# A change to a kernel

A Trainium2 kernel in Tile. Each change is traced through the code before it is run; then its result is given, and at the end why.

## The inputs

From the reference program:

~~~python
D_MODEL = 1024
BATCH = 1
SEQ = 256
DEPTH = 2
CHUNK = 64
Q_BLOCK = 128
NORM_EPS = 1e-6
NEG_INF = -1e30
N_EVEN = (DEPTH + 1) // 2
N_ODD = DEPTH // 2
RWKV_HEAD_DIM = 64
RWKV_WIDTH = D_MODEL // 2
RWKV_HEADS = RWKV_WIDTH // RWKV_HEAD_DIM
DECAY_LORA = 64
ICLR_LORA = 64
GATE_LORA = 160
RWKV_GN_EPS = 1e-5 * RWKV_HEAD_DIM
RWKV_SPLITS = (RWKV_WIDTH, 2 * RWKV_WIDTH, 3 * RWKV_WIDTH,
               3 * RWKV_WIDTH + DECAY_LORA, 3 * RWKV_WIDTH + DECAY_LORA + ICLR_LORA)
RWKV_COLS = 3 * RWKV_WIDTH + DECAY_LORA + ICLR_LORA + GATE_LORA
S5_WIDTH = D_MODEL - RWKV_WIDTH
S5_GROUP = 16
S5_GROUPS = S5_WIDTH // S5_GROUP
S5_STATE = 64
S5_DT_MIN = 1e-3
S5_DT_MAX = 1e-1
IN_COLS = RWKV_COLS + S5_WIDTH
MIX_WIDTH = RWKV_WIDTH + S5_WIDTH
DIFF_HEAD_DIM = 64
DIFF_V_DIM = 2 * DIFF_HEAD_DIM
DIFF_HEADS = D_MODEL // DIFF_V_DIM
DIFF_WIDTH = DIFF_HEADS * DIFF_V_DIM
MEM_LEN = 256
MEM_HEADS = 4
MEM_HEAD_DIM = D_MODEL // MEM_HEADS
D_FF = 2816
N_EXPERTS = 8
TOP_K = 2
def setup_inputs(seed=0):
    out = dict(first_inputs(seed))
    for name, value in second_inputs(seed + 1).items():
        if name != "x":
            out[name + "_2"] = value
    return out
def setup_inputs(seed=0):
    import zlib
    import numpy as np
    out = dict(_drawn_inputs(seed))
    spreads = {}
    factors = {'norm_xattn': 4.273,
     'norm_mem': 4.042,
     'xa_q_gain': 4.222,
     'xa_k_gain': 3.902,
     'rw_k_k': 8.0,
     's5_lam_re': 64.0,
     's5_b_glu': 2.932,
     'da_lam_q1': 4.105,
     'norm1_g_2': 5.443,
     'q_norm_g_2': 48.912,
     'k_norm_g_2': 44.296,
     'sg_norm_g_2': 64.0,
     'norm2_g_2': 21.605,
     'moe_b_router': 4.763,
     'sg_b_2': 8.0}
    for name, (base, spread) in spreads.items():
        noise = np.random.default_rng([zlib.crc32(name.encode()), seed]).standard_normal(out[name].shape)
        drawn = base * np.exp(spread * noise) if base else spread * noise
        out[name] = jnp.asarray(drawn.astype(out[name].dtype))
    for name, factor in factors.items():
        out[name] = (out[name] * factor).astype(out[name].dtype)
    return out
~~~

## The kernel

This version passes the check below. Parts that the changes do not touch are left out, as marked.

~~~python
import math
from contextlib import ExitStack
import numpy as np
import concourse.bass as bass
import concourse.tile as tile
from concourse import mybir
from concourse.masks import make_identity
F32 = mybir.dt.float32
F32R = mybir.dt.float32r
I32 = mybir.dt.int32
U32 = mybir.dt.uint32
AF = mybir.ActivationFunctionType
ALU = mybir.AluOpType
AX = mybir.AxisListType.X
PSUM = bass.MemoryType.PSUM
# ... lines 16 to 29 left out
XI, XP = 8, ('A', None)
# ... lines 31 to 33 left out
NE = 6
NP = 2
# ... lines 36 to 59 left out
def layout(I, phases):
    A = {}
    cols, off = [], {}
    def col(name, v):
        v = np.asarray(v, np.float32).reshape(-1, 128).T
        off[name] = (sum(c.shape[1] for c in cols), v.shape[1])
        cols.append(v)
    def dup(v):
        return np.concatenate([v, v])
    A["x"] = tok(I["x"][0])
    A["mem"] = tok(I["mem"][0])
    for l in range(2):
        for n in ("norm_mix", "norm_xattn", "norm_mem", "norm_ffn"):
            col(n + str(l), I[n][l])
        for n in ("xa_q_gain", "xa_k_gain"):
            col(n + str(l), I[n][l])
# ... lines 76 to 84 left out
    zb = {"WA": w[:, 1536:1664], "G0": w[:, 1664:1792], "G1": np.concatenate([w[:, 1792:1824], pad], 1),
          "Z": np.zeros((1024, 128), np.float32)}
    mu = I["rw_mu"][0]
    mub = {"WA": mu[1536:1664], "G0": mu[1664:1792], "G1": np.concatenate([mu[1792:], pad[0]])}
# ... lines 89 to 92 left out
        zb["u" + str(i)] = w[:, 1824 + i * 128:1824 + i * 128 + 128]
    A["w_z"] = s_tiles([zb[n] for n in ZB])
    col("mu", np.concatenate([mub[n] for n in ZB if n in mub]))
    for n in ("w0", "a0", "k_k", "k_a", "ln_w", "ln_b"):
        col("rw_" + n, I["rw_" + n][0])
    col("rw_r_k", I["rw_r_k"][0].reshape(512))
    A["wau"] = np.concatenate([I["rw_w_up"][0], I["rw_a_up"][0]], 0)
    A["gu0"] = np.ascontiguousarray(I["rw_g_up"][0, :128])
    A["gu1"] = np.ascontiguousarray(I["rw_g_up"][0, 128:])
    sx, tx = np.arange(64)[:, None], np.arange(64)[None, :]
# ... lines 103 to 109 stand in the diff
    A["rwc"] = np.concatenate([a.astype(np.float32) for a in rwc], 1)
    def gpl(a):
        return np.ascontiguousarray(a.reshape(16, 2, 64).transpose(1, 2, 0)).reshape(128, 16)
    s5 = [gpl(I["s5_lam_re"][0]), gpl(I["s5_lam_im"][0]),
          gpl(np.repeat(I["s5_log_dt"][0][:, None], 64, 1))]
    A["s5l"] = np.concatenate(s5, 1)
    def bd(a):
        o = np.zeros((2, 64, 16, 2, 16), np.float32)
        for i in range(2):
            o[i, :, :, i] = a.reshape(16, 2, 64, 16)[:, i].transpose(1, 0, 2)
        return o.reshape(128, 512)
    A["s5b"] = np.concatenate([bd(I["s5_b_re"][0]), bd(I["s5_b_im"][0])], 1)
    A["s5c"] = np.concatenate([bd(I["s5_c_re"][0].transpose(0, 2, 1)), bd(I["s5_c_im"][0].transpose(0, 2, 1))], 1)
    col("s5_d", I["s5_d"][0])
    col("s5_b_glu", I["s5_b_glu"][0])
# ... lines 125 to 128 left out
    col("da_q_gain", dup(I["da_q_gain"][0]))
    col("da_k_gain", dup(I["da_k_gain"][0]))
    col("da_sub_gain", I["da_sub_gain"][0])
    for n in ("q1", "k1", "q2", "k2"):
        col("lam_" + n, np.concatenate([I["da_lam_" + n][0], np.zeros(64, np.float32)]))
    q, k = np.arange(256)[:, None], np.arange(256)[None, :]
    d = np.where(k // 64 <= q // 64, -np.abs(q - k), NEG).astype(np.float32)
    A["dist"] = np.ascontiguousarray(np.concatenate([d[:128, :128], d[128:]], 1))
# ... lines 137 to 140 left out
    cs = np.concatenate([np.cos(ar), np.cos(ar), np.cos(ac), np.cos(ac)], 1)
    sn = np.concatenate([-np.sin(ar), np.sin(ar), -np.sin(ac), np.sin(ac)], 1)
    A["rope"] = np.concatenate([tok(cs), tok(sn)], 2).astype(np.float32)
    def swap(v):
        return v.reshape(2, 2, 16)[:, ::-1].reshape(64)
    for l in range(2):
        col("norm1_" + str(l), I["norm1_g_2"][l])
        col("norm2_" + str(l), I["norm2_g_2"][l])
        col("sg_b" + str(l), I["sg_b_2"][l])
        for i in range(3):
            col("conv%d_%d" % (l, i), I["conv_w_2"][l, i])
            col("fconv%d_%d" % (l, i), I["ffn_conv_w_2"][l, i])
        qg, kg = I["q_norm_g_2"][l], I["k_norm_g_2"][l]
        A["rows%d" % l] = np.ascontiguousarray(np.broadcast_to(
            np.concatenate([qg, swap(qg), kg, swap(kg), I["sg_norm_g_2"][l]]), (128, 512)))
# ... lines 156 to 162 left out
    for e in range(8):
        g, u = m_tiles(I["moe_w_gate"][0, e]), m_tiles(I["moe_w_up"][0, e])
        d = d_tiles(I["moe_w_down"][0, e])
        mt.append(np.concatenate([np.stack([a.reshape(7, 2, 128, 2048) for a in (g, u, d)], 1).reshape(42, 128, 2048)]))
    A["w_moe"] = np.concatenate(mt)
# ... lines 168 to 170 left out
    A["cols"] = np.ascontiguousarray(np.concatenate(cols, 1))
# ... lines 172 to 174 left out
def build(tc, dram, off, out, phases):
    nc = tc.nc
    ctx = ExitStack()
    cp = ctx.enter_context(tc.tile_pool(name="cp", bufs=1))
# ... lines 179 to 183 left out
    ps_i, pace, rounds, ready, nxt, rq, raw_i = 0, None, 0, None, None, None, -1
    V, S, G, T = nc.vector, nc.scalar, nc.gpsimd, nc.tensor
# ... lines 186 to 189 left out
    def psB(shape=(128, 512)):
        return pp.tile(list(shape), F32, tag="B", name="psB", bufs=2)
    def psC(shape=(128, 512)):
        return pp.tile(list(shape), F32, tag="C", name="psC", bufs=2)
# ... lines 194 to 200 left out
    def col(name, i=0):
        o, n = off[name]
        return cols[:, o + i:o + i + 1]
# ... lines 204 to 206 left out
    ident = cp.tile([128, 128], F32, name="ident")
    make_identity(nc, ident)
    np_ = ctx.enter_context(tc.tile_pool(name="np", bufs=1, side="right", reuse_waits="tile"))
    def wt(name, i):
# ... lines 211 to 216 left out
        for j in range(2):
            s = slice(j * 1024, j * 1024 + 1024)
# ... lines 219 to 225 left out
            if rawc == 1024:
                r = slice(0, 1024)
            hi = wp.tile([128, 1024], F32R, tag="whi", name="whi", bufs=nw)
            lo = wp.tile([128, 1024], F32R, tag="wlo", name="wlo", bufs=nw)
            S.copy(hi, raw[:, r])
            V.tensor_tensor(lo, raw[:, r], hi.bitcast(F32), op=ALU.subtract)
            h2.append((hi, lo))
        def cut(o, n):
            hi, lo = h2[o // 1024]
            return hi[:, o % 1024:o % 1024 + n], lo[:, o % 1024:o % 1024 + n]
        return cut
    def drive(*gens, bg=iter(()), slow=iter(()), every=1):
        nonlocal rounds
        gens = list(gens)
        while gens:
# ... lines 241 to 248 left out
            if pace is None:
                next(bg, None)
            else:
                with tc.issue_after(pace.ins):
                    next(bg, None)
    def every(g, n):
        while True:
            for _ in range(n):
                next(g, None)
            yield
    def every_n(g, n):
        i = 0
        for _ in g:
# ... lines 262 to 264 left out
    def idle(n):
        for _ in range(n):
            yield
    def chain(*fns):
        for f in fns:
            yield from f
    def mm3(ps, ah, al, bh, bl, st, sp):
        T.matmul(ps, ah, bh, start=st, stop=False)
        T.matmul(ps, ah, bl, start=False, stop=False)
        T.matmul(ps, al, bh, start=False, stop=sp)
    def rsqrt(x, n, eng=None, pool=None):
# ... lines 276 to 280 left out
        V.tensor_scalar(t.bitcast(I32), x.bitcast(I32), 1, None, op0=ALU.logical_shift_right)
        V.tensor_scalar(y.bitcast(I32), t.bitcast(I32), -1.0, 1597463007.0, op0=ALU.mult, op1=ALU.add)
        V.tensor_scalar(xm, x, -0.5, None, op0=ALU.mult)
        for _ in range(3):
# ... lines 285 to 292 left out
    def rms_fold(ss, n, count, eps, rm):
# ... lines 294 to 296 left out
        V.tensor_tensor(x, ss, r2[:, :, None].to_broadcast([128, 2, n]), op=ALU.mult)
        x2 = x.rearrange("p t n -> p (t n)")
        V.tensor_scalar(x2, x2, eps, None, op0=ALU.add)
# ... lines 300 to 303 left out
    def split(hi, lo, src, scale=None):
# ... lines 305 to 324 left out
    def norm_part(nm, x, n, t):
        hi, lo, ss, gain, tag = nm[:5]
        ts = slice(t * 128, t * 128 + 128)
        ps = psA((128, 4, 128), tag)
# ... lines 329 to 351 left out
    def norm_end(nm):
        hi, lo, ss, gain, tag = nm[:5]
# ... lines 354 to 376 left out
        ps = psC((128, 2, 128))
# ... lines 378 to 384 left out
        ps = [psA(tag=tag) for _ in range(2)]
# ... lines 386 to 435 left out
    def mem_kv(l, tag, st, xp=None):
# ... lines 437 to 450 left out
        def heads_T(c, kn, ks):
            for t in range(2):
                for a in range(2):
                    s = slice(a * 256, a * 256 + 256)
                    V.tensor_scalar(kn[t][:, s], kn[t][:, s], ks[t][:, a:a + 1], None, op0=ALU.mult)
                pt = psC((128, 4, 128))
                for b in range(4):
                    T.transpose(pt[:, b], kn[t][:, b * 128:(b + 1) * 128], ident)
                for b in range(2):
                    S.activation(kT[:, 4 * c + b:4 * c + 4:2, t * 128:t * 128 + 128], pt[:, b::2], AF.Copy,
                                 scale=gk[:, b:b + 1])
# ... lines 462 to 486 left out
    def open_kv(l):
        mem_ctx[l] = ExitStack()
        mem_pools[l] = mem_ctx[l].enter_context(
            tc.tile_pool(name="kv%d" % l, bufs=1, side="right", reuse_waits="tile"))
# ... lines 491 to 507 left out
    def xattn(l):
# ... lines 509 to 512 left out
        def attn(c):
# ... lines 514 to 527 left out
            pT = ap.tile([128, 2, 2, 256], F32, tag="pT", name="pT", bufs=2)
# ... lines 529 to 554 left out
            for b2 in range(2):
                po = psA((128, 2, 256), XP[c]) if XP[c] else psB((128, 2, 256))
# ... lines 557 to 567 left out
    def diff_attn():
# ... lines 569 to 573 left out
        G.tensor_scalar(dr, dist, 1.0, None, op0=ALU.mult)
# ... lines 575 to 627 left out
        def attn(c):
            qT, kT, v = qkvs[c]
            po = [psA((128, 4, 128), "A") for _ in range(2)]
            for i2 in range(2):
                pts = [psC((128, 3, 128)) for _ in range(2)]
                for t in range(2):
                    n = 128 * (t + 1)
                    sc = [psB((128, 2, 256)) for _ in range(2)]
                    for x in range(2):
# ... lines 637 to 639 left out
                        for a in range(2):
                            g = slice(64 * a, 64 * a + 64)
                            pm = T.matmul(sc[a][:, x, :n], qT[g, i, t * 128:t * 128 + 128], kT[g, i, :n],
# ... lines 643 to 659 left out
                    for x in range(2):
                        for m in range(t + 1):
                            pm = T.transpose(pts[x][:, t + m], p[:, 0, x, m * 128:(m + 1) * 128], ident)
                    yield pm
                for x in range(2):
                    i = 2 * i2 + x
                    at = ap.tile([128, 3, 128], F32, tag="at", name="at", bufs=2)
# ... lines 667 to 670 left out
                    pm = T.matmul(po[1][:, i], at[:, 2], v[:, 1, hs], start=False, stop=True)
# ... lines 672 to 683 left out
            for t in range(2):
# ... lines 685 to 687 left out
                for i in range(4):
                    pm = T.transpose(pt[:, i], on[:, i], ident)
# ... lines 690 to 692 left out
        def paced(g):
            nonlocal pace
            for pm in g:
                pace = None
                yield
        tags, qkvs = [None], {}
        for _ in qkv(0):
            pass
        tags[0] = "D"
        pace = None
# ... lines 703 to 708 left out
        pace = None
        drive(paced(attn(1)), bg=every(kv, R1))
        drive(kv)
        pace = None
# ... lines 713 to 716 left out
        S.activation(o, ps, AF.Copy, scale=w[1])
# ... lines 718 to 720 left out
    def block2(l):
# ... lines 722 to 752 left out
        for t in range(2):
            S.copy(qr[:, t], psq[t])
# ... lines 755 to 759 left out
        for b2 in range(2):
            pt = psC((128, 2, 2, 128))
            for a in range(2):
                for t in range(2):
                    b = 2 * b2 + a
                    T.transpose(pt[:, a, t], q[:, t, b * 128:(b + 1) * 128], ident)
            S.copy(qT[:, 2 * b2:2 * b2 + 2].rearrange("p a t -> p (a t)"), pt.rearrange("p a t c -> p (a t c)"))
        kr = ap.tile([128, 2, 128], F32, name="bkr")
# ... lines 768 to 770 left out
        for t in range(2):
            S.copy(kr[:, t], psk[t][:, :128])
            S.activation(v[:, t], psk[t][:, 128:256], AF.Copy, scale=rm[t])
            S.activation(su[:, t], psk[t][:, 256:], AF.Copy, scale=rm[t])
        r = head_norm([kr[:, t] for t in range(2)], rm, 2, 64)
        for t in range(2):
            rk = ap.tile([128, 2, 64], F32, tag="rk", name="rk", bufs=2)
            rotate(rk, kr[:, t], 1, t, 2)
            for g in range(2):
                S.activation(k[:, t, g], rk[:, g, None].to_broadcast([128, 2, 64]), AF.Copy, scale=r[t][:, g:g + 1])
        kT = ap.tile([128, 2, 256], F32, name="bkT")
        def attn():
            pt = psC((128, 2, 2, 128))
            for g in range(2):
                for t in range(2):
                    T.transpose(pt[:, g, t], k[:, t, g].rearrange("p d c -> p (d c)"), ident)
            S.copy(kT.rearrange("p g t -> p (g t)"), pt.rearrange("p g t c -> p (g t c)"))
            yield
            def soft(g, t):
                sc = [psB((128, 2, 256)) if t == 0 else psA((128, 2, 256), "D") for _ in range(2)]
                for b in range(2):
                    for x in range(2):
                        r = slice(64 * x, 64 * x + 64)
# ... lines 794 to 799 left out
                for x in range(2):
                    V.tensor_reduce(nm[:, x], sc[x], axis=AX, op=ALU.max, negate=True)
                    V.tensor_tensor(nb[:, x], nm[:, x], rr[:, x], op=ALU.mult)
                    for b in range(2):
                        S.activation(p[:, x, b], sc[x][:, b], AF.Exp, bias=nb[:, x, b:b + 1],
                                     scale=rr[:, x, b:b + 1], accum_out=sm[:, x, b:b + 1])
# ... lines 806 to 811 left out
            pTs = [ap.tile([128, 4, 2, 256], F32, tag="bpT", name="bpT", bufs=2) for _ in range(2)]
            def turn(g, t, p):
                for x in range(2):
                    pt = psC((128, 2, 2, 128))
                    for b in range(2):
                        for m in range(2):
                            T.transpose(pt[:, b, m], p[:, x, b, m * 128:(m + 1) * 128], ident)
                    V.tensor_copy(pTs[g][:, x::2, :, t * 128:(t + 1) * 128], pt)
                    yield
            def out(g):
                po = psB((128, 2, 256))
                for b in range(2):
                    for x in range(2):
                        for m in range(2):
                            T.matmul(po[64 * x:64 * x + 64, b], v[:, m, 64 * g:64 * g + 64], pTs[g][:, 2 * b + x, m],
                                     start=m == 0, stop=m == 1)
                s = slice(2 * g, 2 * g + 2)
                split(mh[:, s].rearrange("p a t -> p (a t)"), ml[:, s].rearrange("p a t -> p (a t)"),
                      po.rearrange("p a t -> p (a t)"))
            pend = []
            for u in [(g, t) for g in range(2) for t in range(2)] + [None, None]:
# ... lines 833 to 835 left out
                if len(pend) > 1 or not u and pend:
                    e = pend.pop(0)
                    yield from turn(*e)
# ... lines 839 to 841 left out
        def rest():
# ... lines 843 to 846 left out
            for t in range(2):
                S.copy(vr[:, t], pss[t][:, :256])
                S.activation(cb[:, t], pss[t][:, 256:], AF.Copy, scale=rm[t])
# ... lines 850 to 854 left out
            for t in range(2):
                S.activation(cx[:, t], psx[t][:, 256:], AF.Copy, scale=rm[t])
                V.scalar_tensor_tensor(cx[:, t], psx[t][:, :256], rm[t], cx[:, t], op0=ALU.mult, op1=ALU.mult)
            go = ap.tile([128, 2, 256], F32, name="bgo")
            pg = psC((128, 2, 4, 64))
# ... lines 860 to 862 left out
            for t in range(2):
                V.tensor_tensor(go[:, t].rearrange("p (a b) -> p a b", a=4), pg[:, t],
                                colr("sg_b%d" % l)[:, :, None].to_broadcast([128, 4, 64]), op=ALU.add)
                V.tensor_tensor(go[:, t], go[:, t], su[:, t], op=ALU.mult)
            yield
            pt = psC((128, 2, 2, 128))
            for b in range(2):
                for t in range(2):
                    T.transpose(pt[:, b, t], go[:, t, b * 128:(b + 1) * 128], ident)
# ... lines 872 to 874 left out
            for b in range(2):
                pt = psC((128, 2, 2, 128))
                for t in range(2):
                    T.transpose(pt[:, 0, t], cx[:, t, b * 128:(b + 1) * 128], ident)
                    T.transpose(pt[:, 1, t], cb[:, t, b * 128:(b + 1) * 128], ident)
# ... lines 880 to 887 left out
    def mix0():
        nonlocal junk_at
        with tc.tile_pool(name="z", bufs=1, reuse_waits="tile") as zp:
# ... lines 891 to 905 left out
            with tc.tile_pool(name="rw", bufs=1, reuse_waits="tile") as rp:
# ... lines 907 to 912 left out
                with tc.tile_pool(name="s5prep", bufs=1, reuse_waits="tile") as sp:
                    s5c = s5_prep(zp, sp)
                def s5():
                    zx.close()
                    sp = s5x.enter_context(tc.tile_pool(name="s5", bufs=1, side="right", reuse_waits="tile"))
                    yield from s5_table(sp, s5c)
                    yield from s5_main(sp, s5c, yab, uT)
                rwkv(rp, zpair, yab, uT, rrow, s5())
                s5x.close()
            with tc.tile_pool(name="mo", bufs=1, reuse_waits="tile") as sp:
# ... lines 923 to 930 left out
    def rwkv(rp, zpair, ya, uT, rrow, s5g):
        def load(name, n, rows=128):
            t = rp.tile([rows, n], F32, name=name)
            S.dma_start(t, dram(name))
            return t
        rwc = load("rwc", 962)
        wau, gu0, gu1 = load("wau", 512), load("gu0", 512), load("gu1", 512, 32)
        mAR, lm, eye = rwc[:, :128], rwc[:, 128:512], rwc[:, 512:576]
        smask, hsel, hblk = rwc[:, 576:832], rwc[:, 832:834], rwc[:, 834:962]
        om = rp.tile([128, 15], F32, name="om")
        V.tensor_scalar(om, colr("mu"), -1.0, 1.0, op0=ALU.mult, op1=ALU.add)
        oka = rp.tile([128, 4], F32, name="oka")
        V.tensor_scalar(oka, colr("rw_k_a"), -1.0, 1.0, op0=ALU.mult, op1=ALU.add)
        hw0 = rp.tile([128, 8], F32, name="hw0")
# ... lines 945 to 950 stand in the diff
            return lm[:, j * 64:(j + 1) * 64][:, None, :].to_broadcast([128, 4, 64])
        def e(name, shape=(128, 256)):
            return rp.tile(list(shape), F32, tag="e", name=name, bufs=NE)
        def t2(name, shape, n=2):
            return mp.tile(list(shape), F32, tag=name, name=name, bufs=n)
        def t3(name, shape, n=2):
            return rp.tile(list(shape), F32, tag=name, name=name, bufs=n)
        def shift(n, ps, o):
            i = blocks.index(n)
            zs = e("zs")
            V.tensor_tensor(zs, ps, rrow, op=ALU.mult)
            S.activation(o, zs, AF.Copy, scale=om[:, i:i + 1])
            V.scalar_tensor_tensor(o[:, 1:], zs[:, :255], col("mu", i), o[:, 1:], op0=ALU.mult, op1=ALU.add)
            return o
        z = {}
        def zgen():
            for i in range(len(ZB) // 2):
                for r in zpair(i):
                    if r is not None:
# ... lines 970 to 973 left out
                        else:
                            o = rp.tile([128, 256], F32, tag="z" + m[0], name="z" + m, bufs={"W": 1, "G": 2, "v": 4}.get(m[0], 3))
# ... lines 976 to 978 left out
                            elif m[0] == "G":
                                S.activation(o, o, AF.Tanh, scale=0.5)
                                G.tensor_scalar(o, o, 0.5, 0.5, op0=ALU.mult, op1=ALU.add)
                    yield
        zg = zgen()
        nonlocal junk_at
        junk_at = (rp, 256)
        kv = mem_kv(0, "D", rp)
        mctx = ExitStack()
        def need(n):
# ... lines 989 to 1009 stand in the diff
        st = {}
        def ew(p):
            wa = need("WA")
            k, r, v = need("k%d" % p), need("r%d" % p), need("v%d" % p)
            ps = slice(p * 128, p * 128 + 128)
            pw = psB((128, 256))
            T.matmul(pw, wau[:64, ps], wa[:64], start=True, stop=True)
            pa = psB((128, 256))
            T.matmul(pa, wau[64:, ps], wa[64:], start=True, stop=True)
            th = e("th")
            S.activation(th, pw, AF.Tanh, scale=0.5, bias=hw0[:, p:p + 1])
            G.tensor_scalar(th, th, 1.0, None, op0=ALU.add)
            kq, sq = e("kq"), e("sq")
            S.activation(sq, k, AF.Square, scale=col("rw_k_k", p))
            S.activation(kq, k, AF.Copy, scale=col("rw_k_k", p))
            a = e("a")
            S.activation(a, pa, AF.Tanh, scale=0.5, bias=hw0[:, 4 + p:5 + p])
            G.tensor_scalar(a, a, 0.5, 0.5, op0=ALU.mult, op1=ALU.add)
            pn = psC((128, 2, 2))
# ... lines 1029 to 1032 left out
            D = t3("D", (128, 4, 65), 4)
            G.memset(D[:, :, 0:1], 1.0)
            S.activation(D[:, :, 1:], ch(th), AF.Exp, scale=cdec)
            S.activation(th, th, AF.Exp, scale=-cdec)
            n2 = t3("n2", (128, 4))
            V.tensor_scalar(n2, pn.rearrange("p a b -> p (a b)"), 1e-24, None, op0=ALU.max)
            rn = rsqrt(n2, 4)
            yield from idle(EI)
            V.tensor_copy(sq.rearrange("p (a b) -> p a b", a=4), rn[:, :, None].to_broadcast([128, 4, 64]))
            pb = psC((128, 2, 128))
            for t in range(2):
# ... lines 1044 to 1052 stand in the diff
            t1 = e("t1")
            V.tensor_scalar(t1, a, col("rw_k_a", p), oka[:, p:p + 1], op0=ALU.mult, op1=ALU.add)
            V.tensor_tensor(t1, t1, k, op=ALU.mult)
            kt = t3("kt", (128, 256), NP)
            V.tensor_tensor(kt, t1, th, op=ALU.mult)
            yield
            V.scalar_tensor_tensor(t1, r, col("rw_r_k", p), t1, op0=ALU.mult, op1=ALU.mult)
            pv = psC((128, 256))
            T.matmul(pv, hblk, t1, start=True, stop=True)
            V.tensor_tensor(ya[:, p], pv, v, op=ALU.mult)
            st[p] = (D, KR, b, kt, v)
# ... lines 1064 to 1114 stand in the diff
                if j == 0:
                    VB = fill0()
                elif j == 1:
                    KT, X = fill1()
                elif j == 2:
# ... lines 1120 to 1167 stand in the diff
            V.tensor_reduce(ms[:, 4:], cq, axis=AX, op=ALU.add)
# ... lines 1169 to 1179 stand in the diff
            ps = slice(p * 128, p * 128 + 128)
            T.matmul(pg, gu0[:, ps], z["G0"], start=True, stop=False)
            T.matmul(pg, gu1[:, ps], need("G1")[:32], start=False, stop=True)
            V.tensor_tensor(ya[:, p], ya[:, p], pg, op=ALU.mult)
            yield
        def slow():
            while "u3" not in z or len(z) < 19:
                yield
            yield from s5g
        def zrest():
            for _ in zg:
# ... lines 1191 to 1200 left out
    def gb(x, n=32):
        return x[:, :, None].to_broadcast([128, 16, n])
    def s5_prep(zp, sp):
# ... lines 1204 to 1231 left out
        V.scalar_tensor_tensor(dt, q, 1.0, s, op0=ALU.add, op1=ALU.mult)
# ... lines 1233 to 1237 left out
        V.scalar_tensor_tensor(rho, q, 1.0, s, op0=ALU.add, op1=ALU.mult)
        tt(rm1, q, s, ALU.mult)
        V.scalar_tensor_tensor(rm1, s, -1.0, rm1, op0=ALU.add, op1=ALU.add)
        n, an = t16("turns"), t16("ang", 3)
# ... lines 1242 to 1245 left out
        c2 = 2029.0 / 2 ** 20
        c3 = 2 * math.pi - c1 - c2
        V.scalar_tensor_tensor(r, n, -c1, th, op0=ALU.mult, op1=ALU.add)
        V.scalar_tensor_tensor(r, n, -c2, r, op0=ALU.mult, op1=ALU.add)
# ... lines 1250 to 1277 left out
        tt(wi, w1, w2, ALU.subtract)
# ... lines 1279 to 1287 left out
        for i, (x, y, op) in enumerate(((wr, wi, ALU.subtract), (wi, wr, ALU.add))):
            G.tensor_tensor(e2[:, i], b3[:, 0], gb(x), op=ALU.mult)
            G.tensor_tensor(bt, b3[:, 1], gb(y), op=ALU.mult)
            G.tensor_tensor(e2[:, i], e2[:, i], bt, op=op)
        WB = zp.tile([128, 4, 2, 128], F32, name="WB")
        for j2 in range(2):
            pt = psC((128, 2, 2, 128))
            for a in range(2):
                for i in range(2):
                    j = 2 * j2 + a
                    T.transpose(pt[:, a, i], e2[:, i, 4 * j:4 * j + 4].rearrange("p g i -> p (g i)"), ident)
            S.copy(WB[:, 2 * j2:2 * j2 + 2], pt)
        pw = [(co, si)]
        for i in range(7):
# ... lines 1302 to 1305 left out
            tt(qc, m1, m2, ALU.subtract)
# ... lines 1307 to 1310 left out
    def s5_table(sp, q):
        ct = sp.tile([128, 16, 128], F32, name="ctab")
        sT = sp.tile([128, 16, 128], F32, name="stab")
        u1 = sp.tile([128, 16, 64], F32, tag="R", name="u1", bufs=NR)
        G.memset(ct[:, :, 0:1], 1.0)
        G.memset(sT[:, :, 0:1], 0.0)
        for i in range(7):
            n = 1 << i
            pc, ps = q["pw"][i]
            a, b = (slice(0, n), slice(n, 2 * n))
            for o, x, y, op in ((ct, pc, ps, ALU.subtract), (sT, ps, pc, ALU.add)):
                G.tensor_tensor(o[:, :, b], ct[:, :, a], gb(x, n), op=ALU.mult)
                G.tensor_tensor(u1[:, :, :n], sT[:, :, a], gb(y, n), op=ALU.mult)
                G.tensor_tensor(o[:, :, b], o[:, :, b], u1[:, :, :n], op=op)
        q["ct"], q["sT"] = ct, sT
        yield
    def s5_main(sp, q, yab, uT):
        ct, sT, rho, WB, cc = q["ct"], q["sT"], q["rho"], q["WB"], q["cc"]
        pc, ps = q["pw"][7]
        yT = yab[:, 4:]
        for j in range(4):
            py = psA((128, 256), "A")
            for x2 in range(2):
                gs = slice(4 * j + 2 * x2, 4 * j + 2 * x2 + 2)
                R = sp.tile([128, 2, 2, 2, 128], F32, tag="R", name="R", bufs=NR)
                for x in range(2):
# ... lines 1337 to 1344 left out
                    cb = ct[:, gp, None, None, :].to_broadcast([128, 2, 2, 128])
                    sb = sT[:, gp, None, None, :].to_broadcast([128, 2, 2, 128])
# ... lines 1347 to 1349 left out
                    G.tensor_tensor(R[:, x, 1], M[:, 1], N[:, 0], op=ALU.subtract)
# ... lines 1351 to 1353 left out
                for c in range(2):
                    for x in range(2):
                        gp = 4 * j + 2 * x2 + x
                        rb = rho[:, gp:gp + 1].to_broadcast([128, 128])
# ... lines 1358 to 1360 left out
                    if c == 0:
                        ye = R[:, :, :, 0, 127]
                        V.tensor_tensor(i2, ye, pc[:, gs, None].to_broadcast([128, 2, 2]), op=ALU.mult)
                        V.tensor_tensor(i3, ye, ps[:, gs, None].to_broadcast([128, 2, 2]), op=ALU.mult)
                        V.tensor_tensor(iv[:, :, 0], i2[:, :, 0], i3[:, :, 1], op=ALU.subtract)
# ... lines 1366 to 1407 left out
    def moe():
# ... lines 1409 to 1413 left out
        G.tensor_scalar(tri, tri0, 1.0, None, op0=ALU.mult)
        G.memset(tri0, 1.0)
        ones = ap.tile([128, 128], F32R, name="ones")
        G.tensor_scalar(ones, tri0, 1.0, None, op0=ALU.mult)
        iota = ap.tile([128, 128], F32, name="iota")
        G.iota(iota, pattern=[[1, 128]], base=-1000, channel_multiplier=0, allow_small_or_imprecise_dtypes=True)
        iota8 = ap.tile([128, 8], F32, name="iota8")
        G.iota(iota8, pattern=[[1, 8]], base=0, channel_multiplier=0, allow_small_or_imprecise_dtypes=True)
# ... lines 1422 to 1459 left out
        def gather(cs, first=False):
# ... lines 1461 to 1479 left out
            ot = ap.tile([128, 2, 2, 128], F32R, tag="ohT", name="ohT", bufs=2)
# ... lines 1481 to 1492 left out
        def expert(base, xh, xl, ot, rs, x, g, scatter=None, mid=None, first=False):
# ... lines 1494 to 1502 left out
            for c in range(7):
# ... lines 1504 to 1523 left out
                hh = ap.tile([128, 4, 128], F32R, tag="mhh", name="mhh", bufs=2)
# ... lines 1525 to 1540 left out
        def pair(e2):
# ... lines 1542 to 1557 left out
    def ffn(l):
# ... lines 1559 to 1565 left out
        first = [[psA((128, 256), g) for g in "AD"], [psB((128, 256)) for _ in range(2)]]
# ... lines 1567 to 1572 left out
        for j in range(22):
# ... lines 1574 to 1594 left out
            hh = ap.tile([128, 256], F32R, tag="hh", name="hh", bufs=6)
# ... lines 1596 to 1602 left out
    for pi, ph in enumerate(phases):
        nxt = gains[phases[pi + 1]] if pi + 1 < len(phases) else None
        if BUFS.get(ph, WBUF) != (nraw, nw, rawc):
# ... lines 1606 to 1609 left out
            wp = wctx.enter_context(tc.tile_pool(name="wp", bufs=1, reuse_waits="tile"))
# ... lines 1611 to 1613 left out
        if ph == "ff1":
            rq, raw_i = (rqn, rqx.enter_context(
                tc.tile_pool(name="rq2", bufs=1, side="right", reuse_waits="tile"))), -1
        with tc.tile_pool(name=ph, bufs=1, reuse_waits="tile") as ap:
# ... lines 1618 to 1665 left out
~~~

## The check

Each version is built for the chip and then run in the instruction-level simulator with its race detector on. The run must end, and the outputs must be finite and agree with the reference within bounds. A version can fail by a data race, a semaphore race, a deadlock, NaN or inf, wrong values, a read of memory that it has not written, or a refusal by the build. The simulator fills memory that was never written with NaN and refuses most reads of bytes that still belong to an earlier tile. Tile gives a tile its slot at its first write; tiles of one tag take their slots in the order in which the code first writes them, while other ready work may be reordered; a deadlock over slots is found when the kernel is built. The race detector takes semaphore waits and drains, with what follows from them, as order. Queue order serves between TensorE's matmuls and transposes, except in the row-tile case below; on another engine it does not order a compute instruction's write after an earlier compute instruction's read, whatever the distance. It also counts as data races, when nothing orders them, two engines on one PSUM bank and 32-partition quadrant, reads included; two matmuls from different row tiles of one tiling mode into one bank and quadrant; and two Pool instructions in which different Q7 cores both read or both write the same 16 partitions, the cores being counted from each operand's start partition. A wait on an engine's compute instruction covers its earlier compute instructions. Most reads of SBUF or PSUM bytes last written under another tensor's name are refused, padding included.

## Change 1, to the kernel above

~~~diff
--- before.py
+++ after.py
@@ -103,7 +103,7 @@
     lm = [((sx >> j) % 2 == 0) & ((tx >> j) % 2 == 1) & (sx >> (j + 1) == tx >> (j + 1)) for j in range(6)]
     half = np.arange(128)[:, None] // 64
     rwc = [np.tile(np.concatenate([sx < tx, sx <= tx], 1), (2, 1)),
-           np.tile(np.concatenate([-1.0 * lm[0]] + [a.T for a in lm[1:]], 1), (2, 1)),
+           np.tile(np.concatenate([-1.0 * lm[0]] + [-1.0 * a.T for a in lm[1:]], 1), (2, 1)),
            np.tile(sx == tx, (2, 1)),
            np.broadcast_to(np.arange(256)[None] % 64 != 0, (128, 256)),
            half == np.arange(2)[None], half == half.T]
@@ -945,6 +945,8 @@
         V.tensor_scalar(hw0[:, :4], colr("rw_w0"), 0.5, None, op0=ALU.mult)
         V.tensor_scalar(hw0[:, 4:], colr("rw_a0"), 0.5, None, op0=ALU.mult)
         blocks = [n for n in ZB if n[0] not in "uZ"]
+        zero = rp.tile([128, 128], F32, name="zero")
+        G.memset(zero, 0.0)
         eyeb = eye[:, None, :].to_broadcast([128, 4, 64])
         mb = mAR[:, None, :].to_broadcast([128, 4, 128])
         def lmb(j):
@@ -989,21 +991,21 @@
             while n not in z:
                 next(zg)
             return z[n]
-        def heads(fn):
+        ROWQ = ((0, 0), (1, 1), (0, 1), (1, 0))
+        ROWH = ((0, 0), (1, 1), (1, 0), (0, 1))
+        QQ = ((0, 0), (0, 1), (1, 0), (1, 1))
+        half = (slice(0, 64), slice(64, 128))
+        def blocks_of(order, fn):
             nonlocal pace
-            for c in range(4):
-                for hh in range(2):
-                    pace = fn(c, slice(64 * hh, 64 * hh + 64))
-        def heads_T(out, x, w=None, n=3):
+            for c2 in range(2):
+                for hh, q in order:
+                    pace = fn(2 * c2 + q, 2 * hh + c2, half[hh], half[q], hh, q, c2)
+        def turn(out, x):
             nonlocal pace
-            lo, hi = slice(0, 64), slice(64, 128)
-            for c in range(4):
-                if c < n:
-                    T.transpose(out(c), w(c), eye[lo])
-                    pace = T.matmul(out(c)[hi], x(c, slice(0, 128)), ident[:, 64:], start=True, stop=True)
-                else:
-                    for g in (lo, hi):
-                        pace = T.matmul(out(c)[g], x(c, g), eye[g], start=True, stop=True)
+            for c2 in range(2):
+                pace = T.transpose(out(c2), x(c2), ident)
+        def two(c2):
+            return slice(2 * c2, 2 * c2 + 2)
         def ch(x):
             return x.rearrange("p (c t) -> p c t", c=4)
         cdec = -0.5 * math.exp(-0.5)
@@ -1044,9 +1046,9 @@
                 T.matmul(pb[:, t], sq[:, t * 128:(t + 1) * 128], ident, start=True, stop=True)
             yield
             V.tensor_tensor(kq, kq, pb.rearrange("p a b -> p (a b)"), op=ALU.mult)
-            KR = t3("KR", (128, 4, 2, 64), NP)
-            V.tensor_tensor(KR[:, :, 0], ch(kq), D[:, :, :64], op=ALU.mult)
-            V.tensor_tensor(KR[:, :, 1], ch(r), D[:, :, 1:], op=ALU.mult)
+            KR = t3("KR", (128, 2, 4, 64), NP)
+            V.tensor_tensor(KR[:, 0], ch(kq), D[:, :, :64], op=ALU.mult)
+            V.tensor_tensor(KR[:, 1], ch(r), D[:, :, 1:], op=ALU.mult)
             b = t3("b", (128, 256), NP)
             V.tensor_tensor(b, kq, a, op=ALU.mult)
             V.tensor_tensor(b, b, th, op=ALU.mult)
@@ -1064,51 +1066,47 @@
             yield
         def mat(p):
             D, KR, b, kt, v = st[p]
-            kr = KR.rearrange("p c a t -> p c (a t)")
-            p1 = psB((128, 4, 128))
-            heads(lambda c, g: T.matmul(p1[g, c], b[g, c * 64:c * 64 + 64], kr[g, c], start=True, stop=True))
-            AR = t2("AR", (128, 4, 128))
-            V.tensor_tensor(AR, p1, mb, op=ALU.mult)
+            W = t2("W", (128, 2, 2, 2, 128))
+            p1 = [psB((128, 2, 2, 128)) for _ in range(2)]
+            for k, x in ((0, b), (1, kt)):
+                blocks_of(ROWH, lambda c, i, f, g, hh, q, c2: T.matmul(
+                    p1[hh][g, k, c2], x[f, c * 64:c * 64 + 64], KR[f, :, c], start=True, stop=True))
+            for hh in range(2):
+                V.tensor_tensor(W[:, hh].rearrange("p k c t -> p (k c) t"), p1[hh].rearrange("p k c t -> p (k c) t"), mb, op=ALU.mult)
             TZ = t2("TZ", (128, 2, 4, 64), 4)
-            V.tensor_tensor(TZ[:, 1], AR[:, :, :64], lmb(0), op=ALU.mult)
+            V.tensor_tensor(TZ[:, 1].rearrange("p (h c) t -> p h c t", h=2), W[:, :, 0, :, :64],
+                            lm[:, None, None, :64].to_broadcast([128, 2, 2, 64]), op=ALU.mult)
             V.tensor_tensor(TZ[:, 1], TZ[:, 1], eyeb, op=ALU.add)
             yield
-            p2 = psB((128, 4, 128))
-            heads(lambda c, g: T.matmul(p2[g, c], kt[g, c * 64:c * 64 + 64], kr[g, c], start=True, stop=True))
-            BR = t2("BR", (128, 4, 128))
-            V.tensor_tensor(BR, p2, mb, op=ALU.mult)
             pt = psC((128, 4, 64))
-            heads_T(lambda c: pt[:, c], lambda c, g: TZ[g, 1, c],
-                    lambda c: TZ[:64, 1, c:c + 2].rearrange("p a t -> p (a t)"))
+            blocks_of(QQ, lambda c, i, f, g, hh, q, c2: T.matmul(pt[g, i], TZ[g, 1, i], eye[g], start=True, stop=True))
             S.copy(TZ[:, 0], pt)
             yield
+            def wide(ps, k):
+                return lambda c2: ps[:, k, c2::2]
             def fill0():
-                VB = t2("VB", (128, 4, 2, 64))
-                px = psB((128, 4, 2, 64))
-                heads_T(lambda c: px[:, c, 0], lambda c, g: v[g, c * 64:c * 64 + 64],
-                    lambda c: v[:64, c * 64:c * 64 + 128])
-                heads_T(lambda c: px[:, c, 1], lambda c, g: b[g, c * 64:c * 64 + 64],
-                    lambda c: b[:64, c * 64:c * 64 + 128])
+                VB = t2("VB", (128, 2, 4, 64))
+                px = psB((128, 2, 4, 64))
+                turn(wide(px, 0), lambda c2: v[:, c2 * 128:c2 * 128 + 128])
+                turn(wide(px, 1), lambda c2: b[:, c2 * 128:c2 * 128 + 128])
                 S.copy(VB, px)
                 return VB
             def fill1():
                 KT = t2("KT", (128, 4, 64))
                 X = t2("X", (128, 4, 2, 64))
-                py = psB((128, 4, 2, 64))
-                heads_T(lambda c: py[:, c, 0], lambda c, g: kt[g, c * 64:c * 64 + 64],
-                    lambda c: kt[:64, c * 64:c * 64 + 128])
-                heads_T(lambda c: py[:, c, 1], lambda c, g: KR[g, c, 0],
-                    lambda c: kr[:64, c], 4)
-                S.copy(KT, py[:, :, 0])
-                S.copy(X[:, :, 0], py[:, :, 1])
+                py = psB((128, 2, 4, 64))
+                turn(wide(py, 0), lambda c2: kt[:, c2 * 128:c2 * 128 + 128])
+                turn(wide(py, 1), lambda c2: KR[:, 0, two(c2)].rearrange("p a b -> p (a b)"))
+                S.copy(KT, py[:, 0])
+                S.copy(X[:, :, 0], py[:, 1])
                 return KT, X
             def fill2():
                 pz = psB((128, 4, 64))
-                heads(lambda c, g: T.matmul(pz[g, c], BR[g, c, :64], VB[g, c, 0], start=True, stop=True))
+                blocks_of(QQ, lambda c, i, f, g, hh, q, c2: T.matmul(pz[g, i], W[g, hh, 1, c2, :64], VB[g, 0, i], start=True, stop=True))
                 S.copy(X[:, :, 1], pz)
             for j in range(5):
                 pY = psC((128, 4, 64))
-                heads(lambda c, g: T.matmul(pY[g, c], AR[g, c, :64], TZ[g, 0, c], start=True, stop=True))
+                blocks_of(QQ, lambda c, i, f, g, hh, q, c2: T.matmul(pY[g, i], W[g, hh, 0, c2, :64], TZ[g, 0, i], start=True, stop=True))
                 Y = t2("Y", (128, 4, 64))
                 V.tensor_tensor(Y, pY, lmb(j + 1), op=ALU.mult)
                 yield
@@ -1120,48 +1118,59 @@
                     fill2()
                 pT = psC((128, 2, 4, 64))
                 lo = 1 if j == 4 else 0
+                for y in range(lo, 2):
+                    blocks_of(QQ, lambda c, i, f, g, hh, q, c2: T.matmul(pT[g, y, i], eye[g], TZ[g, y, i], start=True, stop=False))
                 if not lo:
-                    heads(lambda c, g: T.matmul(pT[g, 0, c], TZ[g, 1, c], Y[g, c], start=True, stop=True))
-                heads(lambda c, g: T.matmul(pT[g, 1, c], Y[g, c], TZ[g, 1, c], start=True, stop=True))
+                    blocks_of(QQ, lambda c, i, f, g, hh, q, c2: T.matmul(pT[g, 0, i], TZ[g, 1, i], Y[g, i], start=False, stop=True))
+                blocks_of(QQ, lambda c, i, f, g, hh, q, c2: T.matmul(pT[g, 1, i], Y[g, i], TZ[g, 1, i], start=False, stop=True))
                 TN = t2("TZ", (128, 2, 4, 64), 4)
-                V.tensor_tensor(TN[:, lo:], TZ[:, lo:], pT[:, lo:], op=ALU.subtract)
+                S.copy(TN[:, lo:], pT[:, lo:])
                 TZ = TN
                 yield
             PQ = t2("PQ", (128, 4, 2, 64))
             pq = psB((128, 4, 128))
-            heads(lambda c, g: T.matmul(pq[g, c], TZ[g, 1, c], X[g, c].rearrange("p a t -> p (a t)"), start=True, stop=True))
+            blocks_of(QQ, lambda c, i, f, g, hh, q, c2: T.matmul(pq[g, i], TZ[g, 1, i], X[g, i].rearrange("p a t -> p (a t)"),
+                                                      start=True, stop=True))
             S.mul(PQ.rearrange("p c a t -> p (c a t)"), pq.rearrange("p c t -> p (c t)"), -1.0)
             yield
             MT = t2("MT", (128, 4, 64))
             HT = t2("HT", (128, 4, 64))
-            pm = psC((128, 4, 2, 64))
-            heads(lambda c, g: T.matmul(pm[g, c, 0], PQ[g, c, 0], VB[g, c, 1], start=True, stop=True))
-            heads(lambda c, g: T.matmul(pm[g, c, 1], PQ[g, c, 0], AR[g, c, 64:], start=True, stop=True))
-            V.tensor_tensor(MT, pm[:, :, 0], eyeb, op=ALU.add)
-            V.tensor_tensor(HT, pm[:, :, 1], KR[:, :, 1], op=ALU.add)
-            yield
             ST = t2("ST", (128, 4, 64))
-            for c in range(3):
-                pS = psC((128, 4, 64))[:, 0]
-                for hh in range(2):
-                    g = slice(64 * hh, 64 * hh + 64)
-                    T.matmul(pS[g], KT[g, c], VB[g, c, 0], start=True, stop=False)
-                    T.matmul(pS[g], VB[g, c, 1], PQ[g, c, 1], start=False, stop=c == 0)
-                    if c:
-                        T.matmul(pS[g], MT[g, c], ST[g, c], start=False, stop=True)
-                V.tensor_scalar(ST[:, c + 1], pS, D[:, c, 64:65], None, op0=ALU.mult)
+            pm = [psC((128, 3, 2, 64)) for _ in range(2)]
+            blocks_of(ROWQ, lambda c, i, f, g, hh, q, c2: T.matmul(pm[q][f, 0, c2], eye[g], eye[g], start=True, stop=False))
+            blocks_of(ROWQ, lambda c, i, f, g, hh, q, c2: T.matmul(pm[q][f, 1, c2], PQ[g, i, 0], W[g, hh, 0, c2, 64:], start=True, stop=True))
+            blocks_of(ROWQ, lambda c, i, f, g, hh, q, c2: T.matmul(pm[q][f, 2, c2], KT[g, i], VB[g, 0, i], start=True, stop=False))
+            blocks_of(ROWQ, lambda c, i, f, g, hh, q, c2: T.matmul(pm[q][f, 0, c2], PQ[g, i, 0], VB[g, 1, i], start=False, stop=True))
+            blocks_of(ROWQ, lambda c, i, f, g, hh, q, c2: T.matmul(pm[q][f, 2, c2], VB[g, 1, i], PQ[g, i, 1], start=False, stop=True))
+            for q in range(2):
+                S.copy(MT[:, q::2], pm[q][:, 0])
+                V.tensor_tensor(ST[:, q + 1:4:2], pm[q][:, 2, :2 - q], D[:, q:3:2, 64:65].to_broadcast([128, 2 - q, 64]), op=ALU.mult)
+                V.tensor_tensor(HT[:, q::2], pm[q][:, 1], KR[:, 1, q::2], op=ALU.add)
+            yield
+            for c in range(1, 3):
+                pS = psC((128, 64))
+                for f in half:
+                    T.matmul(pS[f], MT[f, c], ST[f, c], start=True, stop=True)
+                V.scalar_tensor_tensor(ST[:, c + 1], pS, D[:, c, 64:65], ST[:, c + 1], op0=ALU.mult, op1=ALU.add)
                 yield
-            po = psB((128, 4, 64))
-            def omm(c, g):
-                T.matmul(po[g, c], AR[g, c, 64:], PQ[g, c, 1], start=True, stop=False)
-                m = T.matmul(po[g, c], BR[g, c, 64:], VB[g, c, 0], start=False, stop=c == 0)
-                return T.matmul(po[g, c], HT[g, c], ST[g, c], start=False, stop=True) if c else m
-            heads(omm)
+            po = [psB((128, 2, 2, 64)) for _ in range(2)]
+            for r in range(2):
+                T.matmul(po[r][half[1 - r], 1 - r], zero[half[r], :64], zero[half[r]], start=True, stop=True)
+            T.matmul(po[1][:64, 1, 0], zero[64:, :64], zero[64:, :64], start=True, stop=True)
+            blocks_of(QQ, lambda c, i, f, g, hh, q, c2: T.matmul(
+                po[q][g, hh, c2], W[g, hh, 0, c2, 64:], PQ[g, i, 1], start=True, stop=False))
+            blocks_of(QQ, lambda c, i, f, g, hh, q, c2: T.matmul(
+                po[q][g, hh, c2], W[g, hh, 1, c2, 64:], VB[g, 0, i], start=False, stop=q != hh or c == 0))
+            blocks_of(ROWH, lambda c, i, f, g, hh, q, c2: T.matmul(
+                po[hh][g, hh, c2], HT[f, c], ST[f, c], start=q != hh, stop=True) if c else pace)
+            ot = t2("ot", (128, 2, 2, 64))
+            V.tensor_tensor(ot, po[0].rearrange("p h c v -> p c h v"), po[1].rearrange("p h c v -> p c h v"), op=ALU.add)
+            ot = ot.rearrange("p c h v -> p (c h) v")
             ms = t2("ms", (128, 8))
-            V.tensor_reduce(ms[:, :4], po, axis=AX, op=ALU.add)
+            V.tensor_reduce(ms[:, :4], ot, axis=AX, op=ALU.add)
             V.tensor_scalar(ms[:, :4], ms[:, :4], 1.0 / 64, None, op0=ALU.mult)
             ct = t2("ct", (128, 4, 64))
-            V.tensor_tensor(ct, po, ms[:, :4, None].to_broadcast([128, 4, 64]), op=ALU.subtract)
+            V.tensor_tensor(ct, ot, ms[:, :4, None].to_broadcast([128, 4, 64]), op=ALU.subtract)
             yield
             cq = e("cq", (128, 4, 64))
             S.activation(cq, ct, AF.Square)
@@ -1169,11 +1178,10 @@
             rs = rms_of(ms[:, 4:], 4, 64, 64e-5)
             V.tensor_tensor(ct, ct, rs[:, :, None].to_broadcast([128, 4, 64]), op=ALU.mult)
             yield
-            pf = psC((128, 4, 64))
-            heads_T(lambda c: pf[:, c], lambda c, g: ct[g, c],
-                    lambda c: ct[:64, c:c + 2].rearrange("p a t -> p (a t)"))
+            pf = psC((128, 256))
+            turn(lambda c2: pf[:, c2 * 128:c2 * 128 + 128], lambda c2: ct[:, two(c2)].rearrange("p a b -> p (a b)"))
             ln = e("ln")
-            S.activation(ln, pf.rearrange("p c t -> p (c t)"), AF.Identity, scale=col("rw_ln_w", p), bias=col("rw_ln_b", p))
+            S.activation(ln, pf, AF.Identity, scale=col("rw_ln_w", p), bias=col("rw_ln_b", p))
             V.tensor_tensor(ya[:, p], ya[:, p], ln, op=ALU.add)
             yield
             pg = psC((128, 256))
~~~

### Trace

1. Hunks in order.
   - `layout`: masks 1 to 5 in `lm` are negated.
   - `zero`: a [128,128] tile in `rp`, memset on Pool.
   - `heads`/`heads_T` become `blocks_of`/`turn`, with index orders ROWQ, ROWH, QQ.
   - `KR` goes from (128,4,2,64) to (128,2,4,64).
   - `mat`, first half: AR and BR merge into `W`; `p1` is two psB tiles; VB, `px` and `py` are re-laid; `pt`, `pz` and `pY` use QQ.
   - `mat`, loop: the `pT` groups start with an identity product, and `TN` is a copy of PSUM.
   - `mat`, end: `pm` is two psC tiles of (128,3,2,64); `ST` is seeded from `pm`; `po` is two psB tiles; `ot` is new.
   - Tail: `pf` is filled by two full transposes.

2. Masks. `Y = pY * lmb(j + 1)` now carries a minus sign. The old update was `TZ - pT`; the new one is meant as TZ plus the product with negative Y. `lmb(0)` was already negative and is unchanged. The sign closes.

3. `zero`. `G.memset(zero, 0.0)` covers all 128 columns before any matmul reads `zero[half[r]]`, and Tile orders Pool against TensorE. The cost is 512 bytes per partition.

4. Index map. `blocks_of` calls fn(c=2*c2+q, i=2*hh+c2, f=half[hh], g=half[q]). First trip of QQ: c2=0, hh=0, q=0 gives c=0, i=0. Middle trip: c2=0, hh=1, q=1 gives c=1, i=2. Last: c2=1, hh=1, q=1 gives c=3, i=3. So chunk parity sits on the partition half and (head, c2) on the free index. `turn` sends 128 columns (q,t) of chunk pair c2 to partitions (q,t), with columns (hh,d) going to `ps[:, k, c2::2]`, that is i=c2 and c2+2. The maps agree.

5. Row tiles of `p1`. `p1[hh][g, k, c2]` reads partitions f=half[hh], so bank hh is fed only by row tile hh. Could two row tiles meet in one bank and quadrant? No: the bank index equals the row index. The tile holds 2*2*128 fp32 = 2 KiB, one bank; the rhs `KR[f, :, c]` has 2*64 = 128 columns. First writes go to p1[0], then p1[1] under ROWH, filling both psB slots; the two V multiplications into W release them.

6. W and the early products. W is 2*2*2*128*4 = 4 KiB per buffer, the same as AR plus BR. `W[:, :, 0, :, :64]` is (hh,c2), matching "(h c)" of TZ. `pt`, `pz` and `pY` read row g and write column g, so each quadrant has one row tile. Each of these groups is a single start=True, stop=True matmul, so clearing written-bits of finished columns costs no data. Closed.

7. `pT`. Lines: `T.matmul(pT[g, y, i], eye[g], TZ[g, y, i], start=True, stop=False)` for every y and i, and only afterwards `T.matmul(pT[g, 0, i], TZ[g, 1, i], Y[g, i], start=False, stop=True)` and the y=1 form. The tile (128,2,4,64) is 2 KiB, one bank. Do the identity products survive until the second pass? The Trainium skill's PSUM page says a first matmul with the start flag clears the written-bits of the whole 2 KiB bank over the quadrants it writes, and that two groups open in one bank and quadrant cannot both use it: the earlier group's next non-start matmul overwrites its partial sum.

8. Run by hand at j=0, half q=0 (quadrants 0 and 1). Start matmuls in order: y=0 with i=0, 2, 1, 3 (c2=0: hh=0, 1; c2=1: hh=0, 1), then y=1 with i=0, 2, 1, 3. Each clears the bits of all earlier ones. After the eighth only columns y=1, i=3 are set. The y=0 pass then finds bits clear and overwrites: pT[0,i] = TZ1ᵀY, with TZ[0] lost for all four i. The y=1 pass overwrites i=0, 2, 1 and adds only at i=3. Half q=1 behaves the same. `S.copy(TN[:, lo:], pT[:, lo:])` therefore drops the "plus TZ" term in seven of eight blocks.

9. Middle trip j=2: TZ has already lost its identity, so Y and the products shrink instead of completing the triangular inverse. Last trip j=4: lo=1, four starts in the half; after them only i=3 keeps its bits, so i=0, 2, 1 are overwritten again. The old code avoided this by using single-matmul groups and subtracting on V. The data stay finite: every column that is read is written, and nothing unwritten is read.

10. `pm`. Row tile q writes bank pm[q], so there is no row conflict. Starts on plane 0 (eye), plane 1, then plane 2; in each half of the output the last start is plane 2, c2=1. Then `pm[q][f, 0, c2]` with start=False overwrites, so MT loses its identity; `pm[q][f, 2, c2]` at c2=0 loses the KT·VB term and at c2=1 adds. ST[1] takes `pm[0][:, 2, 0]`, hence a wrong state too.

11. ST slices. q=0: ST[:,1:4:2] = 1, 3 from D 0, 2. q=1: ST[:,2:4:2] = 2 from D 1. Then c=1, 2 add D·MT·ST. `pS` reads row f and writes column f. The shapes and decay indices close.

12. `po`. Zero writes into po[r] come from row half[r]; the W products enter po[q] from row q; the HT products enter po[hh] from row hh. Each bank keeps one row tile. Coverage: po[r] on its other half gets plane 1-r from zero and plane r from HT, and the skipped c=0 case (q=0, hh=1) is filled by `po[1][:64, 1, 0]`. No unwritten PSUM reaches V. The groups are again opened together: in half q the four starts (hh, c2) end at hh=1, c2=1, so the later `W[g, hh, 1, ...]` product overwrites three of four.

13. One instruction takes both `po` tiles. `V.tensor_tensor(ot, po[0]..., po[1]..., op=ALU.add)` has two PSUM tensor inputs. The Trainium skill's PSUM page says VectorE may take at most one; given two, the second reads as zeros with no error. This is a second fault of value; whether the build refuses it is not shown by any printed line.

14. `pf` and space. `ct[:, two(c2)]` has i=2*c2 and 2*c2+1. The rearrange of `ot` is "p c h v -> p (c h) v", so its index is 2*c2+hh, and the pair is (hh=0, 1) of one c2. The transposed columns are (q,t), chunk order. Closed. Growth is 512 bytes plus 2 KiB for `ot`; the total cannot be formed.

15. Forecast. By the page's rule, certain on every schedule, because TensorE writes land in issue order, is the loss of the accumulated identity and state terms in `pT`, met first, then in `pm` and `po`. The lost terms are order-one parts of the triangular inverse and the state, and the group normalisation after them rescales rather than hides the error. The two-PSUM-input add in step 13 would corrupt values as well, or could be refused by the build, which leaves a smaller chance of H. Finite, wrong outputs are expected.

Verdict before the run: it gives wrong values (chance of passing: 9 in 100).

### Result

The version was refused by the build.

~~~text
AssertionError: tensor_tensor: in0 and in1 cannot both be in PSUM; an instruction reads at most one non-scalar input from PSUM (copy one to SBUF first)
  line 1204, in rwkv: drive(chain(mat(0), mat(2)), chain(idle(SG), mat(1), mat(3)), chain(ew(2), ew(3)),
  line 243, in drive: next(g)
  line 270, in chain: yield from f
  line 1167, in mat: V.tensor_tensor(ot, po[0].rearrange("p h c v -> p c h v"), po[1].rearrange("p h c v -> p c h v"), op=ALU.add)
~~~

## Trying a fix

Step 13 found this fault: the message's in0 and in1 at line 1167 are po[0] and po[1], both PSUM; lines 1204, 243 and 270 only call mat. One half must reach SBUF first. Steps 7, 10 and 12 also hold, so in pT, pm and po this patch closes each group before another starts in its bank and quadrants.

~~~diff
--- before.py
+++ after.py
@@ -1120,8 +1120,10 @@
                 lo = 1 if j == 4 else 0
                 for y in range(lo, 2):
-                    blocks_of(QQ, lambda c, i, f, g, hh, q, c2: T.matmul(pT[g, y, i], eye[g], TZ[g, y, i], start=True, stop=False))
-                if not lo:
-                    blocks_of(QQ, lambda c, i, f, g, hh, q, c2: T.matmul(pT[g, 0, i], TZ[g, 1, i], Y[g, i], start=False, stop=True))
-                blocks_of(QQ, lambda c, i, f, g, hh, q, c2: T.matmul(pT[g, 1, i], Y[g, i], TZ[g, 1, i], start=False, stop=True))
+                    def tmm(c, i, f, g, hh, q, c2):
+                        T.matmul(pT[g, y, i], eye[g], TZ[g, y, i], start=True, stop=False)
+                        if y == 0:
+                            return T.matmul(pT[g, 0, i], TZ[g, 1, i], Y[g, i], start=False, stop=True)
+                        return T.matmul(pT[g, 1, i], Y[g, i], TZ[g, 1, i], start=False, stop=True)
+                    blocks_of(QQ, tmm)
                 TN = t2("TZ", (128, 2, 4, 64), 4)
                 S.copy(TN[:, lo:], pT[:, lo:])
@@ -1138,9 +1140,11 @@
             ST = t2("ST", (128, 4, 64))
             pm = [psC((128, 3, 2, 64)) for _ in range(2)]
-            blocks_of(ROWQ, lambda c, i, f, g, hh, q, c2: T.matmul(pm[q][f, 0, c2], eye[g], eye[g], start=True, stop=False))
-            blocks_of(ROWQ, lambda c, i, f, g, hh, q, c2: T.matmul(pm[q][f, 1, c2], PQ[g, i, 0], W[g, hh, 0, c2, 64:], start=True, stop=True))
-            blocks_of(ROWQ, lambda c, i, f, g, hh, q, c2: T.matmul(pm[q][f, 2, c2], KT[g, i], VB[g, 0, i], start=True, stop=False))
-            blocks_of(ROWQ, lambda c, i, f, g, hh, q, c2: T.matmul(pm[q][f, 0, c2], PQ[g, i, 0], VB[g, 1, i], start=False, stop=True))
-            blocks_of(ROWQ, lambda c, i, f, g, hh, q, c2: T.matmul(pm[q][f, 2, c2], VB[g, 1, i], PQ[g, i, 1], start=False, stop=True))
+            def pmm(c, i, f, g, hh, q, c2):
+                T.matmul(pm[q][f, 0, c2], eye[g], eye[g], start=True, stop=False)
+                T.matmul(pm[q][f, 0, c2], PQ[g, i, 0], VB[g, 1, i], start=False, stop=True)
+                T.matmul(pm[q][f, 1, c2], PQ[g, i, 0], W[g, hh, 0, c2, 64:], start=True, stop=True)
+                T.matmul(pm[q][f, 2, c2], KT[g, i], VB[g, 0, i], start=True, stop=False)
+                return T.matmul(pm[q][f, 2, c2], VB[g, 1, i], PQ[g, i, 1], start=False, stop=True)
+            blocks_of(ROWQ, pmm)
             for q in range(2):
                 S.copy(MT[:, q::2], pm[q][:, 0])
@@ -1158,12 +1162,15 @@
                 T.matmul(po[r][half[1 - r], 1 - r], zero[half[r], :64], zero[half[r]], start=True, stop=True)
             T.matmul(po[1][:64, 1, 0], zero[64:, :64], zero[64:, :64], start=True, stop=True)
-            blocks_of(QQ, lambda c, i, f, g, hh, q, c2: T.matmul(
-                po[q][g, hh, c2], W[g, hh, 0, c2, 64:], PQ[g, i, 1], start=True, stop=False))
-            blocks_of(QQ, lambda c, i, f, g, hh, q, c2: T.matmul(
-                po[q][g, hh, c2], W[g, hh, 1, c2, 64:], VB[g, 0, i], start=False, stop=q != hh or c == 0))
+            def omm(c, i, f, g, hh, q, c2):
+                last = q != hh or c == 0
+                T.matmul(po[q][g, hh, c2], W[g, hh, 0, c2, 64:], PQ[g, i, 1], start=True, stop=False)
+                m = T.matmul(po[q][g, hh, c2], W[g, hh, 1, c2, 64:], VB[g, 0, i], start=False, stop=last)
+                return m if last else T.matmul(po[q][g, hh, c2], HT[f, c], ST[f, c], start=False, stop=True)
+            blocks_of(QQ, omm)
             blocks_of(ROWH, lambda c, i, f, g, hh, q, c2: T.matmul(
-                po[hh][g, hh, c2], HT[f, c], ST[f, c], start=q != hh, stop=True) if c else pace)
+                po[hh][g, hh, c2], HT[f, c], ST[f, c], start=True, stop=True) if c and q != hh else pace)
             ot = t2("ot", (128, 2, 2, 64))
-            V.tensor_tensor(ot, po[0].rearrange("p h c v -> p c h v"), po[1].rearrange("p h c v -> p c h v"), op=ALU.add)
+            S.copy(ot, po[0].rearrange("p h c v -> p c h v"))
+            V.tensor_tensor(ot, po[1].rearrange("p h c v -> p c h v"), ot, op=ALU.add)
             ot = ot.rearrange("p c h v -> p (c h) v")
             ms = t2("ms", (128, 8))
~~~

The add now has one PSUM input. Every accumulating group in pT, pm and po ends before the next start in its bank and quadrants, while each bank and quadrant keeps its one row tile and the skipped c == 0 block keeps its zeros. The patch adds no tile. The open risks are the change's 2.5 KiB growth from zero and ot, whose room cannot be totalled, and schedule or slot faults that the early refusal hid. Chance of passing: 77 in 100.

The patched version was refused by the build.

~~~text
ValueError: Not enough space for pool "s5" with 25.1875 kb per partition, max_allocated=0 in MemoryType.SB. There was 24.96875 kb per partition left
  Pool allocated at kernel.py:917
  line 1678, in kernel: nc, arrays = make(inputs)
  line 1674, in make: build(tc, dram, off, out, phases)
  line 1660, in build: ctx.close()
~~~

### A second try, on top of the first

The first fault is gone: tracing passes the add. A space fault it hid now shows. Pool s5 needs 25.1875 kb of 24.96875 kb left, 0.21875 kb or 224 bytes short; lines 1678, 1674 and 1660 only unwind to ctx.close(). The first try added no tile, so the change's own tiles are to blame. Its zero in rp, open around s5, holds 128 fp32, or 512 bytes; ot adds two of 1 KiB, likely also live. The repair must free at least 224 bytes without touching s5. The off-diagonal 64 by 64 blocks of hblk, half == half.T, are already zeros on either row half, so zero is needless: each 128-column product becomes two of 64. The sum can be formed in ct, of the same 256 values, so ot goes too.

~~~diff
--- before.py
+++ after.py
@@ -946,6 +946,4 @@
         V.tensor_scalar(hw0[:, 4:], colr("rw_a0"), 0.5, None, op0=ALU.mult)
         blocks = [n for n in ZB if n[0] not in "uZ"]
-        zero = rp.tile([128, 128], F32, name="zero")
-        G.memset(zero, 0.0)
         eyeb = eye[:, None, :].to_broadcast([128, 4, 64])
         mb = mAR[:, None, :].to_broadcast([128, 4, 128])
@@ -1160,6 +1158,8 @@
             po = [psB((128, 2, 2, 64)) for _ in range(2)]
             for r in range(2):
-                T.matmul(po[r][half[1 - r], 1 - r], zero[half[r], :64], zero[half[r]], start=True, stop=True)
-            T.matmul(po[1][:64, 1, 0], zero[64:, :64], zero[64:, :64], start=True, stop=True)
+                zb = hblk[half[r], half[1 - r]]
+                for c2 in range(2):
+                    T.matmul(po[r][half[1 - r], 1 - r, c2], zb, zb, start=True, stop=True)
+            T.matmul(po[1][:64, 1, 0], hblk[64:, :64], hblk[64:, :64], start=True, stop=True)
             def omm(c, i, f, g, hh, q, c2):
                 last = q != hh or c == 0
@@ -1170,13 +1170,12 @@
             blocks_of(ROWH, lambda c, i, f, g, hh, q, c2: T.matmul(
                 po[hh][g, hh, c2], HT[f, c], ST[f, c], start=True, stop=True) if c and q != hh else pace)
-            ot = t2("ot", (128, 2, 2, 64))
+            ct = t2("ct", (128, 4, 64))
+            ot = ct.rearrange("p (c h) v -> p c h v", h=2)
             S.copy(ot, po[0].rearrange("p h c v -> p c h v"))
             V.tensor_tensor(ot, po[1].rearrange("p h c v -> p c h v"), ot, op=ALU.add)
-            ot = ot.rearrange("p c h v -> p (c h) v")
             ms = t2("ms", (128, 8))
-            V.tensor_reduce(ms[:, :4], ot, axis=AX, op=ALU.add)
+            V.tensor_reduce(ms[:, :4], ct, axis=AX, op=ALU.add)
             V.tensor_scalar(ms[:, :4], ms[:, :4], 1.0 / 64, None, op0=ALU.mult)
-            ct = t2("ct", (128, 4, 64))
-            V.tensor_tensor(ct, ot, ms[:, :4, None].to_broadcast([128, 4, 64]), op=ALU.subtract)
+            V.tensor_tensor(ct, ct, ms[:, :4, None].to_broadcast([128, 4, 64]), op=ALU.subtract)
             yield
             cq = e("cq", (128, 4, 64))
~~~

Dropping zero frees 512 bytes against 224 missing, and dropping ot frees 2 KiB more, so the change adds no tile bytes that the older kernel lacked. The zero products keep their row tiles and cover the same columns. The in-place mean subtraction reads and writes the same elements, and ct has its readers later in mat only. What remains is a race, a slot deadlock or a wrong value that no run has yet reached. Chance of passing: 84 in 100.

The patched version passed the check.

The last run confirms both cures for the check, the one-PSUM-input add and the room for s5; the patched version was not run on a chip. Regrouping pT, pm and po was not tested alone, so its need rests on the written-bits rule that step 7 gives and not on a run. It gives up the interleaving of open groups. Blaming ot as "likely also live" guessed at the left-out line that opens mp; dropping zero alone frees enough for the printed shortfall. No other printed place needs mending.

## Why change 1 failed

One VectorE instruction may take one tensor input from PSUM; the message and the Trainium skill's PSUM page both give this rule. The older kernel kept `po` as one tile, so no add of two PSUM tiles was needed. The builder raises the assertion while `mat` is traced, so no value is computed.

The second fault is one of space: pools that are open together must fit in a partition's SBUF. The older kernel had neither `zero` nor `ot`. `W` takes just the bytes of AR and BR, so the change's growth is `zero` and the two `ot` buffers. Tracing had to end before this refusal could show, since it came while `ctx.close()` ran in `build`.

On a chip. The build refuses this version, so no program exists and nothing reaches a chip.

The trace in hindsight. Step 13 found the exact line, quoted the one-PSUM-input rule, and then treated the result as "a second fault of value", leaving the refusal open. Step 15 ranked `pT` first, as certain on every schedule and met first, and forecast finite, wrong outputs; the build refused the version before any output was computed. What was not checked is the stage at which each fault is met: an operand that the instruction may not take can be refused when the kernel is built, before any matmul runs.

Step 14 counted the growth of 512 bytes plus 2 KiB and rightly left the total open. The second refusal shows that space was a real fault, short by less than `zero` alone.

The written-bits counts in steps 7, 8, 10 and 12 follow the page's rule, but no run had the open groups without a refusal by the build, so their effect on the outputs is not shown.

Step 9 is loose: the claim that Y shrinks was asserted, not computed. Its claim that TZ has lost its identity is also too wide, since by step 8's own count the block y=1, i=3 keeps its TZ term.

To carry over. When a change splits a PSUM accumulator into two tiles and adds them afterwards, check that the VectorE add has at most one tensor input in PSUM. Rank an illegal operand that the build can refuse above any wrong value, since the build comes before the first instruction runs. Where the space total cannot be formed, treat each added tile as a possible refusal, and look for a constant or a dead tile that can serve instead.
